# A change to a kernel

A Trainium2 kernel in Tile. Each change is traced through the code before it is run; then its result is given, and at the end why.

## The inputs

From the reference program:

~~~python
D_MODEL = 2048
BATCH = 1
SEQ = 512
DEPTH = 1
D_MIX = D_MODEL
GLA_WIDTH = D_MIX // 2
MLSTM_WIDTH = D_MIX - GLA_WIDTH
GLA_HEADS = 4
MLSTM_HEADS = 4
GLA_DV = GLA_WIDTH // GLA_HEADS
GLA_DK = GLA_DV // 2
MLSTM_DV = MLSTM_WIDTH // MLSTM_HEADS
MLSTM_DQK = MLSTM_DV // 2
GLA_QK = GLA_HEADS * GLA_DK
MLSTM_QK = MLSTM_HEADS * MLSTM_DQK
GLA_LOWRANK = 16
GLA_TAU = 16.0
CONV_WIDTH = 4
CHUNK = 64
D_FF = 4 * D_MODEL
ALPHA = (2.0 * DEPTH) ** 0.25
BETA = (8.0 * DEPTH) ** -0.25
LN_EPS = 1e-5
N_MOD = 6
SPLITS = (GLA_QK, GLA_QK, GLA_WIDTH, GLA_WIDTH, GLA_LOWRANK,
          MLSTM_QK, MLSTM_QK, MLSTM_WIDTH, MLSTM_WIDTH, MLSTM_HEADS, MLSTM_HEADS)
D_IN = sum(SPLITS)
kernel_name = "hybrid_gla_mlstm_deepnorm_adaln"
_first_inputs = setup_inputs
_narrow_inputs = setup_inputs
~~~

The reference program's inputs, by name, type and shape:

~~~text
x: float32 [1, 512, 2048]
c: float32 [1, 2048]
w_ada: float32 [1, 2048, 12288]
b_ada: float32 [1, 12288]
w_in: float32 [1, 2048, 6168]
gla_w_alpha_up: float32 [1, 16, 512]
gla_b_alpha: float32 [1, 512]
gla_norm_g: float32 [1, 1024]
mlstm_conv_w: float32 [1, 4, 1024]
mlstm_conv_b: float32 [1, 1024]
mlstm_b_i: float32 [1, 4]
mlstm_b_f: float32 [1, 4]
mlstm_norm_g: float32 [1, 1024]
w_out: float32 [1, 2048, 2048]
ln1_g: float32 [1, 2048]
ln1_b: float32 [1, 2048]
w_ff1: float32 [1, 2048, 8192]
w_ff2: float32 [1, 8192, 2048]
ln2_g: float32 [1, 2048]
ln2_b: float32 [1, 2048]
~~~

## The kernel

This version passes the check below. Parts that the changes do not touch are left out, as marked.

~~~python
import numpy as np
from contextlib import ExitStack
import concourse.bass as bass
import concourse.tile as tile
from concourse import mybir
from concourse.masks import make_identity
from concourse._compat import with_exitstack
F32 = mybir.dt.float32
F32R = mybir.dt.float32r
I32 = mybir.dt.int32
AF = mybir.ActivationFunctionType
ALU = mybir.AluOpType
PSUM = bass.MemoryType.PSUM
P = 128
S = 512
NT = S // P
D = 2048
KT = D // P
DFF = 4 * D
NH = 4
DV = 256
CB = 512
NCB = D // CB
ALPHA = 2.0 ** 0.25
EPS = 1e-5
RATE = 1.6
TB = 7
TAU = 16.0
QSCALE = 128.0 ** -0.5
GQ, GK, GV, GR, GA = 0, 512, 1024, 2048, 3072
MQ, MK, MV, MO, MI = 3088, 3600, 4112, 5136, 6160
MANUAL = {mybir.EngineType.DVE, mybir.EngineType.Activation}
# ... lines 33 to 38 left out
):
    nc = tc.nc
    V, A, T, G = nc.vector, nc.scalar, nc.tensor, nc.gpsimd
    const = ctx.enter_context(tc.tile_pool(name="const", bufs=1))
    uy = ctx.enter_context(tc.tile_pool(name="uy", bufs=KT))
    strm = ctx.enter_context(tc.tile_pool(name="strm", bufs=3))
    side = tc.alloc_tile_pool(name="side", bufs=1, side="right")
    psum = {}
    def psum_pools(n):
        psum["mm"] = tc.alloc_tile_pool(name=f"ps{n}", bufs=n, space=PSUM)
        psum["aux"] = tc.alloc_tile_pool(name=f"pa{n}", bufs=8 - n, space=PSUM)
    def psum_release():
        psum["aux"].release()
        psum["mm"].release()
    def mm_bank(name):
        return psum["mm"].tile([P, CB], F32, tag="mm", name=name)
    def aux_bank(name):
        return psum["aux"].tile([P, CB], F32, tag="aux", name=name)
    psum_pools(7)
    ident = const.tile([P, P], F32, name="ident")
    make_identity(nc, ident)
    ones = const.tile([P, P], F32, name="ones")
    G.memset(ones, 1.0)
    neghalf = const.tile([P, 16], F32, name="neghalf")
    G.memset(neghalf, -0.5)
    rows_c = const.tile([KT, P], F32, name="rows_c")
# ... lines 65 to 67 left out
    cs = const.tile([P, KT], F32, name="cs")
    A.activation(cs, ctp[:, :KT], AF.Silu)
    def load_cols(name, parts):
        n = sum(r for _, r in parts)
        rt = side.tile([n, P], F32, tag="rawb", bufs=3, name=name + "_r")
        at = 0
        for ap, r in parts:
            nc.sync.dma_start(rt[at:at + r, :], ap)
            at += r
        tp = aux_bank(name + "_p")
        T.transpose(tp[:, :n], rt, ident[:n, :n])
        ct = const.tile([P, n], F32, name=name + "_c")
        V.tensor_copy(ct, tp[:, :n])
        return ct
    def rows(ap):
        return ap.rearrange("o (j p) -> (o j) p", p=P)
    cA = load_cols("cA", [(rows(b_ada), 96)])
    mod = const.tile([P, 96], F32, name="mod")
    def split(hi, lo, src, eng=None):
        A.copy(hi, src)
        (eng or V).tensor_tensor(lo, src, hi, ALU.subtract)
    def raw_unit(src, r0, c0, n, name):
        raw = strm.tile([P, 2, CB], F32, tag="raw", bufs=3, name=name)
        nc.sync.dma_start(raw[:, :, :n],
                          src[r0:r0 + 2 * P, c0:c0 + n].rearrange("(t p) c -> p t c", p=P))
        return raw
    def w_unit(src, r0, c0, n, name, eng=None):
        raw = raw_unit(src, r0, c0, n, name + "r")
        hi = strm.tile([P, 2, CB], F32R, tag="hi", name=name + "h")
        lo = strm.tile([P, 2, CB], F32R, tag="lo", name=name + "l")
        split(hi[:, :, :n], lo[:, :, :n], raw[:, :, :n], eng)
        return hi, lo
    def ring_b(k, name):
        return side.tile([P, CB], F32, tag="rawb", bufs=3, name=name)
    def matvec(src, c0, scal, name, ring, dual=False):
        n = 2 if dual else 1
        acc = [side.tile([P, CB], F32, tag="aacc", bufs=2, name=f"{name}_{i}") for i in range(n)]
# ... lines 105 to 118 left out
    def to_cols(acc, name):
        mp = aux_bank(name)
        for i in range(4):
            T.matmul(mp[:, i:i + 1], lhsT=acc[:, i * P:(i + 1) * P], rhs=ones[:, 0:1],
                     start=True, stop=True)
        return mp[:, :4]
    def ada_block(v, b, ring=ring_b):
        acc = yield from matvec(w_ada, v * D + b * CB, lambda k: cs[:, k:k + 1], f"wa{v}_{b}",
                                ring, v == SC1)
        o = v * KT + b * 4
        V.tensor_tensor(mod[:, o:o + 4], to_cols(acc, f"mp{v}_{b}"), cA[:, o:o + 4], ALU.add)
        if v in (SC1, SC2):
            V.tensor_scalar(mod[:, o:o + 4], mod[:, o:o + 4], 1.0, None, ALU.add)
        yield
    def modc(v, k):
        return mod[:, v * KT + k:v * KT + k + 1]
    bqk = const.tile([P, 8], F32, name="bqk")
# ... lines 136 to 157 left out
    def bg_step(n=1):
        for _ in range(n):
            next(bg, None)
    credit = [0.0]
    def bg1(kp):
        credit[0] += RATE
        n = int(credit[0])
        credit[0] -= n
        bg_step(n)
    u_hi, u_lo = [None] * KT, [None] * KT
    def uy_tiles(k, name):
        h = uy.tile([P, S], F32R, tag="h", name=f"{name}h{k}")
        l = uy.tile([P, S], F32R, tag="l", name=f"{name}l{k}")
        return h, l
    def mm_T(bank, whi, wlo, t, j, k, act, last, tk=slice(0, S)):
        uh, ul = act[0][k][:, tk], act[1][k][:, tk]
        sl = slice(j * P, (j + 1) * P)
        T.matmul(bank, lhsT=whi[:, t, sl], rhs=uh, start=k == 0, stop=False)
        T.matmul(bank, lhsT=whi[:, t, sl], rhs=ul, start=False, stop=False)
        T.matmul(bank, lhsT=wlo[:, t, sl], rhs=uh, start=False, stop=k == last)
    def mm_N(bank, whi, wlo, t, tt, k, act, last):
        uh, ul = act[0][k], act[1][k]
        sl = slice(tt * P, (tt + 1) * P)
        T.matmul(bank, lhsT=uh[:, sl], rhs=whi[:, t, :], start=k == 0, stop=False)
        T.matmul(bank, lhsT=uh[:, sl], rhs=wlo[:, t, :], start=False, stop=False)
        T.matmul(bank, lhsT=ul[:, sl], rhs=whi[:, t, :], start=False, stop=k == last)
    def group_T(src, c0, name, act, step=None, n=CB, banks=None, tk=slice(0, S)):
        banks = banks or [mm_bank(f"{name}b{j}") for j in range(n // P)]
        for kp in range(KT // 2):
            hi, lo = w_unit(src, kp * 2 * P, c0, n, f"{name}w{kp}")
            for j in range(n // P):
                for t in range(2):
                    mm_T(banks[j][:, tk], hi, lo, t, j, 2 * kp + t, act, KT - 1, tk)
            if step:
                step(kp)
        return banks
    def group_N(src, r0, c0, nk, name, act, step=None, tts=range(NT), eng=None):
        banks = {tt: mm_bank(f"{name}b{tt}") for tt in tts}
        for kp in range(nk // 2):
            hi, lo = w_unit(src, r0 + kp * 2 * P, c0, CB, f"{name}w{kp}", eng)
            for tt in tts:
                for t in range(2):
                    mm_N(banks[tt], hi, lo, t, tt, 2 * kp + t, act, nk - 1)
            if step:
                step(kp)
        return banks
    ypool = tc.alloc_tile_pool(name="ypool", bufs=NT)
    mix = tc.alloc_tile_pool(name="mix", bufs=1)
    def tt2k(name, shape=(P, S)):
        return mix.tile(list(shape), F32, tag="t", bufs=TB, name=name)
    def ring_t(k, name):
        return tt2k(name) if k % 3 else ring_b(k, name)
    gq, gk = [], []
    first = [(GQ, 512), (GK, 384)]
# ... lines 212 to 228 left out
    for b in range(NCB):
        xb = ypool.tile([P, NT, CB], F32, tag="y", name=f"xb{b}")
        nc.sync.dma_start(xb, xr[:, :, b * CB:(b + 1) * CB])
        xbs.append(xb)
        for _ in ada_block(SC1, b, ring_t):
# ... lines 234 to 244 left out
    def shifts():
        for b in range(NCB):
            yield from ada_block(SH1, b, ring_t)
    sh = shifts()
    def sh_step(kp):
        for _ in range(1 if len(gk) < NH else 4):
            next(sh, None)
    def evac_qk(bank, name, scale=None, pad=0):
        o = mix.tile([P, 516], F32, tag="qk", bufs=8, name=name)
        if pad:
            G.memset(o[:, 0:pad], 0.0)
        if scale is None:
            A.copy(o[:, pad:pad + S], bank)
        else:
            A.activation(o[:, pad:pad + S], bank, AF.Copy, scale=scale)
        return o
# ... lines 261 to 275 left out
    def v_tiles(name):
        vt = [mix.tile([P, NH, 258], F32, tag="v", bufs=NT, name=f"{name}{t}") for t in range(NT)]
        for t in vt:
            G.memset(t[:, :, 256:258], 1.0)
        return vt
    def proj_v(c0, name, vt, gs, step, eng=None):
        for g in gs:
            banks = group_N(w_in, 0, c0 + g * CB, KT, f"{name}{g}", act_u, step, eng=eng)
            for tt in range(NT):
                A.copy(vt[tt][:, 2 * g:2 * g + 2, 0:DV],
                       banks[tt].rearrange("p (h d) -> p h d", d=DV))
    gv = v_tiles("gv")
    def u_step(kp):
        bg_step(5)
        if kp >= 5:
            for k in range(4 * (kp - 5), 4 * (kp - 4)):
                u_tile(k, "u", True)
    proj_v(GV, "gv", gv, (0,), sh_step)
    for _ in sh:
# ... lines 295 to 300 left out
    wg = strm.tile([P, 2, CB], F32, tag="raw", bufs=3, name="wg")
# ... lines 302 to 306 left out
    for half in range(2):
        ghi = strm.tile([P, 8, P], F32R, tag="hi", name=f"ghi{half}")
        glo = strm.tile([P, 8, P], F32R, tag="lo", name=f"glo{half}")
# ... lines 310 to 316 left out
    gall = mix.tile([P, S], F32, tag="row", bufs=3, name="gall")
    A.copy(gall, gbank)
    gaT = gall[:16]
    wal = mix.tile([16, S], F32, tag="row", bufs=3, name="wal")
    nc.scalar.dma_start(wal, w_alpha)
    bif = mix.tile([NH, 2], F32, name="bif")
# ... lines 323 to 327 left out
    y = [ypool.tile([P, D], F32, tag="y", name=f"y{t}") for t in range(NT)]
    maskbig = const.tile([P, P], F32, name="maskbig")
# ... lines 330 to 332 left out
    keep = const.tile([P, P], I32, name="keep")
# ... lines 334 to 338 left out
    for i in range(2):
        z = const.tile([P, P], F32, name=f"sT{i}")
        G.memset(z, 0.0)
        sTb.append(z)
    def log_sigmoid(z, name, shape=(P, S)):
        e = tt2k(name + "e", shape)
        A.activation(e, z, AF.Abs)
        A.activation(e, e, AF.Exp, scale=-1.0)
        A.activation(e, e, AF.Ln, bias=1.0)
        o = tt2k(name + "o", shape)
        V.scalar_tensor_tensor(o, z, 0.0, e, ALU.min, ALU.subtract)
        return o
    gss = mix.tile([P, NH, NT], F32, name="gss")
    grs = mix.tile([P, NH, NT], F32, name="grs")
    def gla_head(h):
        zb = aux_bank(f"z{h}")
        T.matmul(zb, lhsT=wal[:, h * P:(h + 1) * P], rhs=gaT, start=True, stop=True)
# ... lines 356 to 370 left out
        k3 = mix.tile([P, NT, 64], F32, tag="k3", bufs=1, name=f"k3_{h}")
        A.activation(q1, c64, AF.Exp)
        A.activation(k2, c64, AF.Exp, scale=-1.0)
        dec = mix.tile([P, NT], F32, tag="dec", bufs=2, name=f"dec{h}")
# ... lines 375 to 390 left out
        st = mix.tile([P, 258], F32, tag="st", bufs=4, name=f"gS{h}")
        for n in range(NT):
# ... lines 393 to 407 left out
            if n < NT - 1:
                kp = aux_bank(f"gkT{h}_{n}")
                T.transpose(kp[:, :P], k5[:, sl], ident)
                kn = mix.tile([P, P], F32, tag="kn", bufs=2, name=f"gkn{h}_{n}")
# ... lines 412 to 414 left out
                if n == 0:
                    V.tensor_copy(st[:, :DV], sb[:, :DV])
                else:
                    V.scalar_tensor_tensor(st[:, :DV], st[:, :DV], dec[:, n:n + 1], sb[:, :DV],
                                           ALU.mult, ALU.add)
# ... lines 420 to 430 left out
    for n in range(NT):
        sl = slice(n * P, n * P + P)
        V.tensor_tensor_scan(gc[:, sl], ones[:NH], lf[:, sl], 0.0, ALU.mult, ALU.add)
    V.tensor_tensor(mi, mi, gc, ALU.subtract)
    mrow = mix.tile([NH, S], F32, tag="row", bufs=3, name="mrow")
    wrow = mix.tile([NH, S], F32, tag="row", bufs=3, name="wrow")
    mprev = mix.tile([NH, NT], F32, name="mprev")
    V.memset(mprev[:, 0:1], 0.0)
    for n in range(NT):
        sl = slice(n * P, n * P + P)
        e = n * P + P - 1
        V.tensor_tensor_scan(mrow[:, sl], mi[:, sl], mi[:, sl], mprev[:, n:n + 1],
                             ALU.max, ALU.max)
        if n < NT - 1:
            V.tensor_tensor(mprev[:, n + 1:n + 2], gc[:, e:e + 1], mrow[:, e:e + 1], ALU.add)
# ... lines 446 to 448 left out
    acol = mix.tile([P, NT, NH], F32, name="acol")
    ecol = mix.tile([P, NT, NH], F32, name="ecol")
# ... lines 451 to 455 left out
    sel = mix.tile([NH, NH, P], F32, tag="row", bufs=3, name="sel")
# ... lines 457 to 459 left out
    mqk = []
    for g, c0 in enumerate((MQ, MK)):
        banks = group_T(w_in, c0, f"mqk{g}", act_u, bg1)
        for h in range(NH):
# ... lines 464 to 471 left out
            A.activation(xp[:, 0:S], o, AF.Silu)
            mqk.append(xp)
    mv = v_tiles("mv")
    proj_v(MV, "mv", mv, (0, 1), bg1)
    def mlstm_head(h):
        mb = aux_bank(f"mb{h}")
        T.matmul(mb, lhsT=sel[:, h, :], rhs=mrow, start=True, stop=True)
# ... lines 479 to 481 left out
        T.matmul(wb, lhsT=sel[:, h, :], rhs=wrow, start=True, stop=True)
        q, k = mqk[h], mqk[NH + h][:, :S]
        wl = mix.tile([P, NT], F32, tag="wl", bufs=2, name=f"wl{h}")
# ... lines 485 to 487 left out
        wk = mix.tile([P, NT], F32, tag="wk", bufs=2, name=f"wk{h}")
# ... lines 489 to 491 left out
        for n in range(NT):
            sl = slice(n * P, n * P + P)
            V.scalar_tensor_tensor(wt[:, sl], mbc[:, sl], acol[:, n, h:h + 1], maskbig,
                                   ALU.subtract, ALU.max)
        A.activation(wt, wt, AF.Exp, scale=-1.0)
        st = mix.tile([P, 258], F32, tag="st", bufs=4, name=f"mC{h}")
        hst = mix.tile([P, NT, 6], F32, tag="hst", bufs=2, name=f"hst{h}")
        hmv = mix.tile([P, NT, 2], F32, tag="hmv", bufs=2, name=f"hmv{h}")
        for n in range(NT):
            sl = slice(n * P, n * P + P)
            sp = aux_bank(f"ms{h}_{n}")
            T.matmul(sp[:, :P], lhsT=k[:, sl], rhs=q[:, sl], start=True, stop=True)
            sT = mix.tile([P, P], F32, tag="msT", bufs=2, name=f"msT{h}_{n}")
# ... lines 505 to 508 left out
            if n:
                T.matmul(ob[:, :DV + 1], lhsT=qw[:, sl], rhs=st[:, :DV + 1],
                         start=False, stop=True)
            dd = mix.tile([P, 1], F32, tag="dd", bufs=2, name=f"dd{h}_{n}")
            V.tensor_scalar(dd, ob[:, DV:DV + 1], -1.0, ecol[:, n, h:h + 1],
                            ALU.mult, ALU.max)
            V.tensor_tensor(dd, dd, ob[:, DV:DV + 1], ALU.max)
            V.reciprocal(dd, dd)
            yo = y[n][:, 1024 + h * DV:1024 + (h + 1) * DV]
# ... lines 518 to 520 left out
            if n < NT - 1:
                kp = aux_bank(f"mkT{h}_{n}")
                T.transpose(kp[:, :P], k[:, sl], ident)
                kn = mix.tile([P, P], F32, tag="kn", bufs=2, name=f"mkn{h}_{n}")
# ... lines 525 to 527 left out
                if n == 0:
                    V.tensor_copy(st[:, :DV + 1], sb[:, :DV + 1])
                else:
                    V.scalar_tensor_tensor(st[:, :DV + 1], st[:, :DV + 1], wl[:, n:n + 1],
                                           sb[:, :DV + 1], ALU.mult, ALU.add)
        hr = mix.tile([P, NT], F32, tag="hr", bufs=2, name=f"hr{h}")
# ... lines 534 to 540 left out
    for g in range(2):
        banks = group_N(w_in, 0, GR + g * CB, KT, f"gr{g}", act_u, bg1)
        for tt in range(NT):
            sg = tt2k(f"sr{g}_{tt}")
            A.activation(sg, banks[tt], AF.Silu)
            for i in range(2):
                h = 2 * g + i
                yo = y[tt][:, h * DV:(h + 1) * DV]
                V.scalar_tensor_tensor(yo, yo, grs[:, h, tt:tt + 1], sg[:, i * DV:(i + 1) * DV],
                                       ALU.mult, ALU.mult)
    y_hi, y_lo = [None] * KT, [None] * KT
    def yT(k):
        tp = aux_bank(f"yT{k}")
        for t in range(NT):
            T.transpose(tp[:, t * P:(t + 1) * P], y[t][:, k * P:(k + 1) * P], ident)
        gcol = glg_c[:, k:k + 1] if k < 8 else mlg_c[:, k - 8:k - 7]
        y_hi[k], y_lo[k] = uy_tiles(k, "y")
        A.activation(y_hi[k], tp, AF.Copy, scale=gcol)
        V.scalar_tensor_tensor(y_lo[k], tp, gcol, y_hi[k], ALU.mult, ALU.subtract)
    def mo_step(kp):
        bg1(kp)
        if kp % 2 == 1:
            for k in range(2 * kp - 2, 2 * kp + 2):
                if k < 12:
                    yT(k)
    for g in range(2):
        banks = group_N(w_in, 0, MO + g * CB, KT, f"mo{g}", act_u, mo_step if g else bg1)
        for tt in range(NT):
            sg = tt2k(f"so{g}_{tt}")
            A.activation(sg, banks[tt], AF.Sigmoid)
            yo = y[tt][:, 1024 + g * CB:1024 + (g + 1) * CB]
            V.tensor_tensor(yo, yo, sg, ALU.mult)
    for k in range(12, KT):
# ... lines 574 to 576 left out
    zp = ctx.enter_context(tc.tile_pool(name="zp", bufs=1))
    hdram = ctx.enter_context(tc.tile_pool(name="hdram", bufs=1, space=bass.MemoryType.DRAM))
    ob = tc.alloc_tile_pool(name="ob", bufs=24)
    ff = tc.alloc_tile_pool(name="ff2", bufs=1)
    def bcast_row(o, col0, name, bank, bs=range(NCB)):
        for b in bs:
            dg = ff.tile([P, CB], F32, tag="tmp", bufs=3, name=f"{name}d{b}")
            for i in range(4):
                k = col0 + 4 * b + i
                V.tensor_scalar(dg[:, i * P:(i + 1) * P], ident, mod[:, k:k + 1], None, ALU.mult)
            bk = bank(f"{name}{b}")
            T.matmul(bk, lhsT=ones, rhs=dg, start=True, stop=True)
            A.copy(o[b], bk)
    def layer_stats(st, name):
        mv_ = zp.tile([P, 2], F32, tag="lmv", bufs=4, name=name + "mv")
        V.bn_aggr(mv_, st)
        rs = zp.tile([P, 1], F32, tag="lrs", bufs=4, name=name + "rs")
        V.tensor_scalar(rs, mv_[:, 1:2], EPS, None, ALU.add)
        G.tensor_tensor(rs, rs, neghalf[:, :1], ALU.pow)
        return mv_[:, 0:1], rs
    g1b = [ob.tile([P, CB], F32, tag="s", name=f"g1b{b}") for b in range(NCB)]
    bcast_row(g1b, G1 * KT, "g1b", aux_bank)
    z = zp.tile([P, NCB, NT, CB], F32, name="z")
    st = zp.tile([P, NT, NCB, 6], F32, name="st")
    ab = zp.tile([P, 2, KT], F32, name="ab")
    def blk(b):
        return slice(b * CB, (b + 1) * CB)
    def cols(ap):
        return ap.rearrange("p (b c) -> p b c", c=CB)
    for t in range(NT):
        nc.scalar.dma_start(z[:, :, t, :], cols(x[t * P:(t + 1) * P, :]))
    def out_proj(b, tts):
        banks = group_N(w_out, 0, b * CB, KT, f"wo{b}_{tts[0]}", (y_hi, y_lo), bg1, tts)
        for tt in tts:
            tmp = ff.tile([P, CB], F32, tag="tmp", bufs=3, name=f"ot{b}_{tt}")
            zs = z[:, b, tt]
            V.tensor_tensor(tmp, banks[tt], g1b[b], ALU.mult)
            V.scalar_tensor_tensor(zs, zs, ALPHA, tmp, ALU.mult, ALU.add)
            V.bn_stats(st[:, tt, b, :], zs)
    HB = 256
    KP = KT // 2
    def quarter(pool, tag, name, **kw):
        return pool.tile([P, 2, HB], F32R, tag=tag, name=name, **kw)
    def split_q(q, src):
        split(q[:, 0], q[:, 1], src)
    ua = {}
    xd = hdram.tile([S, D], F32, name="xd")
    def norm1(half):
# ... lines 625 to 628 left out
        for k in range(KT):
            tp = aux_bank(f"zT{half}_{k}")
            for i, t in enumerate(tts):
                T.transpose(tp[:, i * P:(i + 1) * P],
                            z[:, k // 4, t, k % 4 * P:(k % 4 + 1) * P], ident)
            uf = uft(f"u2f{half}_{k}")
            A.activation(uf[:, :HB], tp[:, :HB], AF.Identity, bias=ab[:, 1, k:k + 1],
                         scale=ab[:, 0, k:k + 1])
            if half == 0:
                q = quarter(ob, "s", f"u1{k}")
            elif k % 2 == 0:
                q = quarter(pa21, "a21", f"u21{k}", bufs=KP)
            else:
                q = quarter(uy, "h", f"u22{k}")
            split_q(q, uf[:, :HB])
            ua[half, k] = q
        for t in tts:
            nc.scalar.dma_start(cols(xd[t * P:(t + 1) * P, :]), z[:, :, t])
    def uft(name):
        return ff.tile([P, CB], F32, tag="tmp", bufs=3, name=name)
    for b in range(NCB - 1):
        out_proj(b, list(range(NT)))
    out_proj(NCB - 1, [0, 1])
    while not mods_done:
        bg_step()
    V.tensor_tensor(ab[:, 0], l1g_c, mod[:, SC2 * KT:(SC2 + 1) * KT], ALU.mult)
    V.tensor_tensor(ab[:, 1], l1b_c, mod[:, SC2 * KT:(SC2 + 1) * KT], ALU.mult)
    V.tensor_tensor(ab[:, 1], ab[:, 1], mod[:, SH2 * KT:(SH2 + 1) * KT], ALU.add)
    out_proj(NCB - 1, [2, 3])
    for _ in bg:
        pass
    gp = aux_bank("g2p")
    T.transpose(gp[:KT, :P], mod[:, G2 * KT:(G2 + 1) * KT], ident)
    g2r = ff.tile([KT, P], F32, name="g2r")
    A.copy(g2r, gp[:KT, :P])
    g2d = hdram.tile([KT, P], F32, name="g2d")
    nc.scalar.dma_start(g2d, g2r)
    norm1(0)
    ff.release()
    side.release()
    pa21 = tc.alloc_tile_pool(name="pa21", bufs=1, side="right")
    hd = [hdram.tile([CB, S], F32, name=f"hd{n}") for n in range(DFF // CB)]
    def uft(name):
        return pa21.tile([P, HB], F32, tag="uf", bufs=2, name=name)
    def store_h(nb, j, h):
        nc.scalar.dma_start(hd[nb][j * P:(j + 2) * P, :].rearrange("(j p) t -> p j t", p=P),
                            h.rearrange("p (j t) -> p j t", j=2))
    def f1_units(nb, halves, banks, step=None):
        for kp in range(KP):
            hi, lo = w_unit(w_ff1, kp * 2 * P, nb * CB, CB, f"f1_{nb}_{halves[0]}_{kp}")
            for j in range(4):
                sl = slice(j * P, (j + 1) * P)
                for t in range(2):
                    for h in halves:
                        o = banks[j][:, h * HB:(h + 1) * HB]
                        q = ua[h, 2 * kp + t]
                        first = kp == 0 and t == 0 and h == halves[0]
                        last = kp == KP - 1 and t == 1 and h == halves[-1]
                        T.matmul(o, lhsT=hi[:, t, sl], rhs=q[:, 0], start=first, stop=False)
                        T.matmul(o, lhsT=hi[:, t, sl], rhs=q[:, 1], start=False, stop=False)
                        T.matmul(o, lhsT=lo[:, t, sl], rhs=q[:, 0], start=False, stop=last)
            if step:
                step(kp)
    zs_ = [z[:, b, 2 * i:2 * i + 2].rearrange("p t c -> p (t c)") for b in range(NCB) for i in range(2)]
    turn = {}
    def scratch(what, at, n):
        turn[what] = (turn.get(what, -1) + 1) % n
        return zs_[at + turn[what]]
    def f1_evac(nb, banks):
        for j in range(0, 4, 2):
            h = scratch("h", 0, 4)
            for t in range(2):
                A.activation(h[:, t * S:(t + 1) * S], banks[j + t], AF.Relu)
            A.activation(h, h, AF.Square)
            store_h(nb, j, h)
    def ln_rows(g_ap, b_ap, b, name, tag="raw"):
        gb = strm.tile([P, 2, CB], F32, tag=tag, bufs=3, name=name)
        for i, ap in enumerate((g_ap, b_ap)):
            nc.sync.dma_start(gb[:, i, :], ap[0:1, blk(b)].broadcast_to([P, CB]))
        return gb
    us = {}
    def sums(i):
        r = strm.tile([P, 4, HB], F32, tag="raw", bufs=3, name=f"sr{i}")
        a11, a12, a21, a22 = (r[:, j] for j in range(4))
        for j, q in enumerate((ua[0, 2 * i], ua[0, 2 * i + 1], ua[1, 2 * i], ua[1, 2 * i + 1])):
            V.tensor_tensor(r[:, j], q[:, 0], q[:, 1], ALU.add)
        V.tensor_tensor(a22, a21, a22, ALU.add)
# ... lines 716 to 723 left out
        us[i] = {1: ua[0, 2 * i], 2: ua[0, 2 * i + 1], 3: s4, 4: ua[1, 2 * i + 1],
                 5: s1, 6: s2, 7: s3}
    banks = [mm_bank(f"f1b{j}") for j in range(4)]
    f1_units(0, (0,), banks)
    norm1(1)
    f1_units(0, (1,), banks)
    f1_evac(0, banks)
    banks = [mm_bank(f"f1c{j}") for j in range(4)]
    f1_units(1, (0, 1), banks, sums)
    f1_evac(1, banks)
    psum_release()
    psf = tc.alloc_tile_pool(name="psf", bufs=8, space=PSUM)
    psum["mm"] = psf
    pa21.release()
    f1p = tc.alloc_tile_pool(name="f1p", bufs=1, side="right")
    def flat(t):
        return t.rearrange("p a b -> p (a b)")
    def f1_slot(name):
        return scratch("f1", 5, 3)
    def w_operands(src, r0, c0, name, between, f_slot):
        raw = flat(raw_unit(src, r0, c0, CB, name))
        b12, b11, b22, b21 = (raw[:, j * HB:(j + 1) * HB] for j in range(4))
        f = f_slot(name + "f")
        t3, n1, t2, t4 = (f[:, j * HB:(j + 1) * HB] for j in range(4))
        bh, bl = (f1p.tile([P, 3 * HB], F32R, tag=g, bufs=3, name=name + g) for g in ("bh", "bl"))
        th, tl = (flat(strm.tile([P, 2, CB], F32R, tag=g, name=name + g)) for g in ("hi", "lo"))
        A.copy(bh, raw[:, HB:])
        V.tensor_tensor(n1, b11, b12, ALU.subtract)
        V.tensor_tensor(t3, b22, b12, ALU.subtract)
        V.tensor_tensor(t2, b22, n1, ALU.add)
        V.tensor_tensor(t4, b21, t2, ALU.subtract)
        if between:
            between.pop(0)()
        A.copy(th, f)
        if between:
            between.pop(0)()
        V.tensor_tensor(bl, raw[:, HB:], bh, ALU.subtract)
        V.tensor_tensor(tl, f, th, ALU.subtract)
        def op(h, l, j):
            return h[:, j * HB:(j + 1) * HB], l[:, j * HB:(j + 1) * HB]
        return {1: op(bh, bl, 0), 3: op(bh, bl, 1), 2: op(bh, bl, 2),
                7: op(th, tl, 0), 5: op(th, tl, 1), 6: op(th, tl, 2), 4: op(th, tl, 3)}
    ORDER = (1, 2, 3, 7, 5, 6, 4)
    CHUNKS = ["SCSCSCSC", "SCSCSCSC", "SCSCSCSC", "SCSCSC"]
    SLOTS = ["hhhhlll", "hhll", "hhhllll", "hhll", "hhhhlll", "ssss", "sssssss", "ssll"]
    NS = 13
    def slot(g, name):
        if g in ("h", "l"):
            return uy.tile([P, S], F32R, tag=g, name=name)
        return ff3.tile([P, S], F32R, tag="s", bufs=NS, name=name)
    def halves(t):
        return t.rearrange("p (e t) -> p e t", e=2)
    def f_slot(name):
        if zfree:
            return scratch("f", 6, 2)
        return ff3.tile([P, 2 * CB], F32, tag="f", bufs=2, name=name)
    hraws = {}
    def h_raw(ft, place=None):
        if ft in hraws:
            return hraws.pop(ft)
        if place is None:
            raw = strm.tile([P, 2, S], F32, tag="raw", bufs=3, name=f"hr{ft}")
        else:
            raw = zs_[place].rearrange("p (t c) -> p t c", t=2)
        r0 = ft % 4 * P
        nc.sync.dma_start(raw, hd[ft // 4][r0:r0 + 2 * P, :].rearrange("(t p) c -> p t c", p=P))
        return raw
    def fetch(ft, place):
        hraws[ft] = h_raw(ft, place)
    def h_split(src, tags, name):
        h, l = (slot(g, f"{name}{e}") for e, g in enumerate(tags))
        split(h, l, src)
        return h, l
    def h_operands(kind, ft, tags):
        raw = h_raw(ft)
        a2 = h_split(raw[:, 1], tags[:2], f"ha{ft}")
        if kind == "C":
            return h_split(raw[:, 0], tags[2:], f"hb{ft}"), a2
        a1 = slot(tags[2], f"hb{ft}")
        split(a1[:, :HB], a1[:, HB:], raw[:, 0, :HB])
        f = f_slot(f"hf{ft}")
        s1, s2, s3, s4 = (f[:, j * HB:(j + 1) * HB] for j in range(4))
        a11, a21, a12, a22 = (raw[:, t, o:o + HB] for t in range(2) for o in (0, HB))
        V.tensor_tensor(s1, a21, a22, ALU.add)
        V.tensor_tensor(s2, s1, a11, ALU.subtract)
        V.tensor_tensor(s3, a11, a21, ALU.subtract)
        V.tensor_tensor(s4, a12, s2, ALU.subtract)
        s12 = h_split(f[:, :S], tags[3:5], f"hc{ft}")
        s34 = h_split(f[:, S:], tags[5:7], f"hd{ft}")
        def op(q, j):
            return tuple(t[:, j * HB:(j + 1) * HB] for t in q)
        return {1: (a1[:, :HB], a1[:, HB:]), 2: op(a2, 0), 4: op(a2, 1), 5: op(s12, 0),
                6: op(s12, 1), 7: op(s34, 0), 3: op(s34, 1)}
    def w_plain(r0, c0, name):
        raw = raw_unit(w_ff2, r0, c0, CB, name)
        hi, lo = (strm.tile([P, 2, CB], F32R, tag=g, name=name + g) for g in ("hi", "lo"))
        split(hi, lo, raw)
        return hi, lo
    units, ft = [], 0
    for c, kinds in enumerate(CHUNKS):
        for b in range(NCB):
            units += [(c, b, p, kind, ft + 2 * p) for p, kind in enumerate(kinds)]
        ft += 2 * len(kinds)
    tail = ft
    hops = {}
    def load(c, p):
        if c < len(CHUNKS) and p < len(CHUNKS[c]):
            ft = sum(2 * len(k) for k in CHUNKS[:c]) + 2 * p
            hops[ft] = h_operands(CHUNKS[c][p], ft, SLOTS[p])
    def prepare2(n):
        if n < len(units):
            c, b, p, kind, ft = units[n]
            name = f"f2_{b}_{ft}"
            if kind == "S":
                ahead.append(w_operands(w_ff2, ft * P, b * CB, name, waiting, f_slot))
            else:
                ahead.append(w_plain(ft * P, b * CB, name))
    zfree = [True]
    ahead, waiting = [], []
    def prepare(n):
        nb, i = divmod(n, KP)
        if nb < DFF // CB:
            ahead.append(w_operands(w_ff1, i * 2 * P, nb * CB, f"f1_{nb}_{i}", waiting, f1_slot))
        else:
            prepare2(n - DFF // CB * KP)
    LOOK = 2
# ... lines 850 to 853 left out
    for nb in range(2, DFF // CB):
        pb = {m: psf.tile([P, 2, HB], F32, tag="mm", name=f"fp{nb}_{m}") for m in ORDER}
        for i in range(KP):
            prepare(nb * KP + i + LOOK)
            ops = ahead.pop(0)
            for m in ORDER:
                (wh, wl), q = ops[m], us[i][m]
                for j in range(2):
                    o, sl = pb[m][:, j], slice(j * P, (j + 1) * P)
                    T.matmul(o, lhsT=wh[:, sl], rhs=q[:, 0], start=i == 0 and j == 0, stop=False)
                    T.matmul(o, lhsT=wh[:, sl], rhs=q[:, 1], start=False, stop=False)
                    T.matmul(o, lhsT=wl[:, sl], rhs=q[:, 0], start=False,
                             stop=i == KP - 1 and j == 1)
            if nb == DFF // CB - 1 and i in (2, 3, 5, 6):
                load(0, (2, 3, 5, 6).index(i))
                if i < 5:
                    fetch(2 * i, i - 2)
        g1, g2 = (scratch("h", 0, 4) for _ in range(2))
        h1, h2 = (g.rearrange("p (j t) -> p j t", j=2) for g in (g1, g2))
        pu = scratch("pu", 4, 1).rearrange("p (e j t) -> p e j t", e=2, j=2)
        p1, u2 = pu[:, 0], pu[:, 1]
        lo_, hi_ = slice(0, HB), slice(HB, S)
        A.copy(p1, pb[1])
        A.copy(h2[:, :, lo_], pb[3])
        V.tensor_tensor(h1[:, :, lo_], p1, pb[2], ALU.add)
        V.tensor_tensor(u2, p1, pb[6], ALU.add)
        V.tensor_tensor(p1, u2, pb[7], ALU.add)
        V.tensor_tensor(u2, u2, pb[5], ALU.subtract)
        V.tensor_tensor(h2[:, :, hi_], p1, pb[5], ALU.subtract)
        V.tensor_tensor(h2[:, :, lo_], h2[:, :, lo_], u2, ALU.add)
        V.tensor_tensor(h1[:, :, hi_], p1, pb[4], ALU.add)
        def relu(gs=(g2, g1)):
            for g in gs:
                A.activation(g, g, AF.Relu)
        def square(nb=nb, gs=(g2, g1)):
            for g, j in zip(gs, (0, 2)):
                A.activation(g, g, AF.Square)
                store_h(nb, j, g)
        waiting += [relu, square]
    ob.release()
    ff3 = ctx.enter_context(tc.tile_pool(name="ff3", bufs=1))
    g2b = [ff3.tile([P, CB], F32, name=f"g2b{b}") for b in range(NCB)]
    g2row = g2d.rearrange("(o j) p -> o (j p)", o=1)
    for b in range(NCB):
        nc.sync.dma_start(g2b[b], g2row[0:1, blk(b)].broadcast_to([P, CB]))
    def x2_block(n, b):
        if b == 3:
            zfree.clear()
        nc.sync.dma_start(z[:, b], xd[:, blk(b)].rearrange("(t p) c -> p t c", p=P))
        gb = ln_rows(ln1_g, ln1_b, b, f"ln1r{b}")
        def part(t):
            V.tensor_tensor(z[:, b, t], z[:, b, t], gb[:, 0, :], ALU.mult)
            V.tensor_tensor(z[:, b, t], z[:, b, t], gb[:, 1, :], ALU.add)
        for t in range(NT):
            at(n + t, lambda t=t: part(t))
    def seven(pb, ops, hq, first, last):
        for m in ORDER:
            (wh, wl), (qh, ql) = ops[m], hq[m]
            alone = m in (1, 5, 6, 7)
            for j in range(2):
                o, sl = pb[m][:, j], slice(j * P, (j + 1) * P)
                T.matmul(o, lhsT=qh[:, sl], rhs=wh, start=first and j == 0, stop=False)
                T.matmul(o, lhsT=qh[:, sl], rhs=wl, start=False, stop=False)
                T.matmul(o, lhsT=ql[:, sl], rhs=wh, start=False,
                         stop=last and alone and j == 1)
    def plain(pb, ops, hq, first, last):
        hi, lo = ops
        for t in range(2):
            qh, ql = hq[t]
            for tt in range(NT):
                sl = slice(tt * P, (tt + 1) * P)
                for e in range(2):
                    m = (2, 3, 4, 8)[tt // 2 * 2 + e]
                    o, cl = pb[m][:, tt % 2], slice((1 - e) * HB, (2 - e) * HB)
                    end = last and t == 1 and tt % 2 == 1
                    T.matmul(o, lhsT=qh[:, sl], rhs=hi[:, t, cl],
                             start=first and m == 8 and t == 0 and tt % 2 == 0, stop=False)
                    T.matmul(o, lhsT=qh[:, sl], rhs=lo[:, t, cl], start=False, stop=False)
                    T.matmul(o, lhsT=ql[:, sl], rhs=hi[:, t, cl], start=False, stop=end)
    def f2_tmp(name):
        return ff3.tile([P, 2, HB], F32, tag="tmp", bufs=4, name=name)
    jobs = {}
    def at(n, fn):
        jobs.setdefault(n, []).append(fn)
    def evac1(pb, q, name):
        p1, u2, u3, c22 = (f2_tmp(f"{name}{j}") for j in range(4))
        A.copy(p1, pb[1])
        V.tensor_tensor(u2, p1, pb[6], ALU.add)
        V.tensor_tensor(u3, u2, pb[7], ALU.add)
        V.tensor_tensor(u2, u2, pb[5], ALU.subtract)
        V.tensor_tensor(c22, u3, pb[5], ALU.subtract)
        q += [p1, u2, u3, c22]
    def evac2(pb, q):
        for t, m in zip(q, (2, 3, 4, 8)):
            V.tensor_tensor(t, t, pb[m], ALU.add)
    def evac3(q, c, b, i):
        hi, e = i // 2, i % 2
        cl = slice((1 - e) * HB, (2 - e) * HB)
        zs = z[:, b, 2 * hi:2 * hi + 2, cl]
        V.tensor_tensor(q[i], q[i], g2b[b][:, cl].unsqueeze(1).broadcast_to([P, 2, HB]), ALU.mult)
        V.scalar_tensor_tensor(zs, zs, 1.0 if c else ALPHA, q[i], ALU.mult, ALU.add)
    for n, (c, b, p, kind, ft) in enumerate(units):
        kinds = CHUNKS[c]
        ns, np_ = kinds.rindex("S"), len(kinds)
        if p == 0:
            pb = {m: psf.tile([P, 2, HB], F32, tag="mm", name=f"gp{c}_{b}_{m}")
                  for m in ORDER + (8,)}
            q = []
            if c == 0:
                at(n + 2, lambda n=n, b=b: x2_block(n + 3, b))
                if b == 0:
                    for i, place in zip(range(4, len(kinds)), (4, 5, 2, 3)):
                        at(n + i // 6 * 3, lambda i=i, place=place: fetch(2 * i, place))
                    for i in range(4, len(kinds)):
                        at(n + i - 3, lambda i=i: load(0, i))
                    relu, square = waiting
                    waiting.clear()
                    at(n + 1, relu)
                    at(n + 2, square)
            if b == NCB - 1:
                for i in range(len(kinds)):
                    at(n + 2 + i * 3 // 2, lambda c=c, i=i: load(c + 1, i))
        for fn in jobs.pop(n, ()) if n < 3 else ():
            fn()
        prepare2(n + LOOK)
        for fn in jobs.pop(n, ()):
            fn()
        first = p == 0 or kind == "C" and "C" not in kinds[:p]
        (seven if kind == "S" else plain)(pb, ahead.pop(0), hops[ft], first,
                                          p == (ns if kind == "S" else np_ - 1))
        if p == max(ns, np_ - 2):
            evac1(pb, q, f"fq{c}_{b}_")
        if p == np_ - 1:
            evac2(pb, q)
            for i in range(4):
                at(n + 1 + i, lambda q=q, c=c, b=b, i=i: evac3(q, c, b, i))
    for n in sorted(jobs):
        for fn in jobs.pop(n):
            fn()
    region.__exit__(None, None, None)
    act = ([], [])
    for i in range(2):
        for h, l in h_operands("C", tail + 2 * i, "ssss"):
            act[0].append(h)
            act[1].append(l)
    w2 = {}
    for b in range(NCB):
        for i in range(2):
            raw = raw_unit(w_ff2, (tail + 2 * i) * P, b * CB, CB, f"wl{b}_{i}")
            for t in range(2):
                V.tensor_tensor(raw[:, t, :], raw[:, t, :], g2b[b], ALU.mult)
                w2[b, 2 * i + t] = h_split(raw[:, t, :], "hl", f"wl{b}_{i}_{t}_")
    gbs = [ln_rows(ln2_g, ln2_b, b, f"ln2r{b}", "hi" if b < 2 else "lo") for b in range(NCB)]
    for t in range(NT):
        sl = slice(t * P, (t + 1) * P)
        for b in range(NCB):
            bank = mm_bank(f"fl{t}_{b}")
            for k in range(4):
                wh, wl_ = w2[b, k]
                hh, hl = act[0][k][:, sl], act[1][k][:, sl]
                T.matmul(bank, lhsT=hh, rhs=wh, start=k == 0, stop=False)
                T.matmul(bank, lhsT=hh, rhs=wl_, start=False, stop=False)
                T.matmul(bank, lhsT=hl, rhs=wh, start=False, stop=k == 3)
            zs = z[:, b, t]
            V.tensor_tensor(zs, zs, bank, ALU.add)
            V.bn_stats(st[:, t, b, :], zs)
        mu, rs = layer_stats(st[:, t], f"l2_{t}")
        nm = zp.tile([P, 1], F32, tag="lnm", bufs=4, name=f"nm{t}")
        V.tensor_scalar(nm, mu, rs, -1.0, ALU.mult, ALU.mult)
        for b in range(NCB):
            zs = z[:, b, t]
            if b % 2 == 0:
                V.scalar_tensor_tensor(zs, zs, mu, gbs[b][:, 0, :], ALU.subtract, ALU.mult)
                V.scalar_tensor_tensor(zs, zs, rs, gbs[b][:, 1, :], ALU.mult, ALU.add)
            else:
                A.activation(zs, zs, AF.Identity, bias=nm, scale=rs)
                V.tensor_tensor(zs, zs, gbs[b][:, 0, :], ALU.mult)
                G.tensor_tensor(zs, zs, gbs[b][:, 1, :], ALU.add)
            nc.sync.dma_start(out[t * P:(t + 1) * P, blk(b)], zs)
    f1p.release()
    psf.release()
_INS = ["x", "c", "w_ada", "b_ada", "w_in", "gla_w_alpha_up", "gla_b_alpha", "gla_norm_g",
        "mlstm_conv_w", "mlstm_conv_b", "mlstm_b_i", "mlstm_b_f", "mlstm_norm_g", "w_out",
        "ln1_g", "ln1_b", "w_ff1", "w_ff2", "ln2_g", "ln2_b"]
_DROP = ("x", "w_ada", "w_in", "gla_w_alpha_up", "mlstm_conv_w", "w_out", "w_ff1", "w_ff2")
def kernel(**inputs):
    import concourse.bacc as bacc
    from concourse.bass_utils import run_bass_kernel_spmd
    nc = bacc.Bacc("TRN2", target_bir_lowering=False, num_devices=1)
    arrays, args = {}, []
    for name in _INS:
# ... lines 1045 to 1048 left out
        args.append(nc.dram_tensor(f"in_{name}_dram", a.shape, mybir.dt.from_np(a.dtype),
                                   kind="ExternalInput").ap())
    args.append(nc.dram_tensor("out_0_dram", (S, D), F32, kind="ExternalOutput").ap())
    with tile.TileContext(nc) as tc:
# ... lines 1053 to 1056 left out
~~~

## The check

Each version is built for the chip and then run in the instruction-level simulator with its race detector on. The run must end, and the outputs must be finite and agree with the reference within bounds. A version can fail by a data race, a semaphore race, a deadlock, NaN or inf, wrong values, a read of memory that it has not written, or a refusal by the build. The simulator fills memory that was never written with NaN and refuses most reads of bytes that still belong to an earlier tile. Tile gives a tile its slot at its first write; tiles of one tag take their slots in the order in which the code first writes them, while other ready work may be reordered; a deadlock over slots is found when the kernel is built.

## Change 1, to the kernel above

~~~diff
--- before.py
+++ after.py
@@ -764,9 +764,22 @@
         return {1: op(bh, bl, 0), 3: op(bh, bl, 1), 2: op(bh, bl, 2),
                 7: op(th, tl, 0), 5: op(th, tl, 1), 6: op(th, tl, 2), 4: op(th, tl, 3)}
     ORDER = (1, 2, 3, 7, 5, 6, 4)
-    CHUNKS = ["SCSCSCSC", "SCSCSCSC", "SCSCSCSC", "SCSCSC"]
-    SLOTS = ["hhhhlll", "hhll", "hhhllll", "hhll", "hhhhlll", "ssss", "sssssss", "ssll"]
-    NS = 13
+    def assign(kinds):
+        free, out, odd = {"h": 16, "l": 16, "s": NS}, [], False
+        for kind in kinds:
+            want = ("hhhhlll", "hhhllll")[odd] if kind == "S" else "hhll"
+            odd ^= kind == "S"
+            if want.count("h") > free["h"] or want.count("l") > free["l"]:
+                n = len(want)
+                want = ("s" * min(n, free["s"]) + "h" * free["h"] + "l" * free["l"])[:n]
+            for g in want:
+                free[g] -= 1
+            assert min(free.values()) >= 0
+            out.append(want)
+        return out
+    NS = 17
+    CHUNKS = ["SCSCSCSC", "SCSSCSSC", "SCSSCSSC", "CCCCCC"]
+    SLOTS = [assign(kinds) for kinds in CHUNKS]
     def slot(g, name):
         if g in ("h", "l"):
             return uy.tile([P, S], F32R, tag=g, name=name)
@@ -829,7 +842,7 @@
     def load(c, p):
         if c < len(CHUNKS) and p < len(CHUNKS[c]):
             ft = sum(2 * len(k) for k in CHUNKS[:c]) + 2 * p
-            hops[ft] = h_operands(CHUNKS[c][p], ft, SLOTS[p])
+            hops[ft] = h_operands(CHUNKS[c][p], ft, SLOTS[c][p])
     def prepare2(n):
         if n < len(units):
             c, b, p, kind, ft = units[n]
@@ -892,44 +905,45 @@
         waiting += [relu, square]
     ob.release()
     ff3 = ctx.enter_context(tc.tile_pool(name="ff3", bufs=1))
-    g2b = [ff3.tile([P, CB], F32, name=f"g2b{b}") for b in range(NCB)]
-    g2row = g2d.rearrange("(o j) p -> o (j p)", o=1)
-    for b in range(NCB):
-        nc.sync.dma_start(g2b[b], g2row[0:1, blk(b)].broadcast_to([P, CB]))
-    def x2_block(n, b):
-        if b == 3:
-            zfree.clear()
-        nc.sync.dma_start(z[:, b], xd[:, blk(b)].rearrange("(t p) c -> p t c", p=P))
-        gb = ln_rows(ln1_g, ln1_b, b, f"ln1r{b}")
-        def part(t):
-            V.tensor_tensor(z[:, b, t], z[:, b, t], gb[:, 0, :], ALU.mult)
-            V.tensor_tensor(z[:, b, t], z[:, b, t], gb[:, 1, :], ALU.add)
+    def f3_slot(name):
+        return ff3.tile([P, S], F32, tag="s", bufs=NS, name=name)
+    def last_load(b, x2):
         for t in range(NT):
-            at(n + t, lambda t=t: part(t))
+            x2.append(f3_slot(f"x2_{b}_{t}"))
+            nc.sync.dma_start(x2[t], xd[t * P:(t + 1) * P, blk(b)])
+    def last_x2(x2, gb, t):
+        V.tensor_tensor(x2[t], x2[t], gb[:, 0, :], ALU.mult)
+        V.tensor_tensor(x2[t], x2[t], gb[:, 1, :], ALU.add)
+    def last_z(b, x2, t):
+        zs = z[:, b, t]
+        V.tensor_tensor(zs, zs, g2b[b], ALU.mult)
+        V.scalar_tensor_tensor(zs, x2[t], ALPHA, zs, ALU.mult, ALU.add)
     def seven(pb, ops, hq, first, last):
         for m in ORDER:
             (wh, wl), (qh, ql) = ops[m], hq[m]
-            alone = m in (1, 5, 6, 7)
             for j in range(2):
                 o, sl = pb[m][:, j], slice(j * P, (j + 1) * P)
-                T.matmul(o, lhsT=qh[:, sl], rhs=wh, start=first and j == 0, stop=False)
+                T.matmul(o, lhsT=qh[:, sl], rhs=wh, start=first(m) and j == 0, stop=False)
                 T.matmul(o, lhsT=qh[:, sl], rhs=wl, start=False, stop=False)
-                T.matmul(o, lhsT=ql[:, sl], rhs=wh, start=False,
-                         stop=last and alone and j == 1)
+                T.matmul(o, lhsT=ql[:, sl], rhs=wh, start=False, stop=last(m) and j == 1)
     def plain(pb, ops, hq, first, last):
         hi, lo = ops
         for t in range(2):
             qh, ql = hq[t]
             for tt in range(NT):
-                sl = slice(tt * P, (tt + 1) * P)
+                sl, j = slice(tt * P, (tt + 1) * P), tt % 2
                 for e in range(2):
                     m = (2, 3, 4, 8)[tt // 2 * 2 + e]
-                    o, cl = pb[m][:, tt % 2], slice((1 - e) * HB, (2 - e) * HB)
-                    end = last and t == 1 and tt % 2 == 1
+                    o, cl = pb[m][:, j], slice((1 - e) * HB, (2 - e) * HB)
                     T.matmul(o, lhsT=qh[:, sl], rhs=hi[:, t, cl],
-                             start=first and m == 8 and t == 0 and tt % 2 == 0, stop=False)
+                             start=first(m) and t == 0 and j == 0, stop=False)
                     T.matmul(o, lhsT=qh[:, sl], rhs=lo[:, t, cl], start=False, stop=False)
-                    T.matmul(o, lhsT=ql[:, sl], rhs=hi[:, t, cl], start=False, stop=end)
+                    T.matmul(o, lhsT=ql[:, sl], rhs=hi[:, t, cl], start=False,
+                             stop=last(m) and t == 1 and j == 1)
+    def uses(kinds):
+        of = {m: "S" for m in (1, 5, 6, 7)} | {m: "SC" for m in (2, 3, 4)} | {8: "C"}
+        at_ = {m: [p for p, kind in enumerate(kinds) if kind in of[m]] for m in of}
+        return {m: (a[0], a[-1]) for m, a in at_.items()}
     def f2_tmp(name):
         return ff3.tile([P, 2, HB], F32, tag="tmp", bufs=4, name=name)
     jobs = {}
@@ -943,33 +957,45 @@
         V.tensor_tensor(u2, u2, pb[5], ALU.subtract)
         V.tensor_tensor(c22, u3, pb[5], ALU.subtract)
         q += [p1, u2, u3, c22]
-    def evac2(pb, q):
-        for t, m in zip(q, (2, 3, 4, 8)):
-            V.tensor_tensor(t, t, pb[m], ALU.add)
-    def evac3(q, c, b, i):
+    def quad(b, i):
         hi, e = i // 2, i % 2
-        cl = slice((1 - e) * HB, (2 - e) * HB)
-        zs = z[:, b, 2 * hi:2 * hi + 2, cl]
-        V.tensor_tensor(q[i], q[i], g2b[b][:, cl].unsqueeze(1).broadcast_to([P, 2, HB]), ALU.mult)
-        V.scalar_tensor_tensor(zs, zs, 1.0 if c else ALPHA, q[i], ALU.mult, ALU.add)
+        return z[:, b, 2 * hi:2 * hi + 2, (1 - e) * HB:(2 - e) * HB]
+    def evac2(pb, q, c, b):
+        for i, m in enumerate((2, 3, 4, 8)):
+            V.tensor_tensor(quad(b, i) if c == 0 else q[i], q[i], pb[m], ALU.add)
+    def evac3(q, b, i):
+        V.tensor_tensor(quad(b, i), quad(b, i), q[i], ALU.add)
+    g2b, g2row = [], g2d.rearrange("(o j) p -> o (j p)", o=1)
     for n, (c, b, p, kind, ft) in enumerate(units):
         kinds = CHUNKS[c]
-        ns, np_ = kinds.rindex("S"), len(kinds)
+        mixed, np_ = "S" in kinds, len(kinds)
         if p == 0:
-            pb = {m: psf.tile([P, 2, HB], F32, tag="mm", name=f"gp{c}_{b}_{m}")
-                  for m in ORDER + (8,)}
+            if mixed:
+                pb = {m: psf.tile([P, 2, HB], F32, tag="mm", name=f"gp{c}_{b}_{m}")
+                      for m in ORDER + (8,)}
+            else:
+                pb = [mm_bank(f"gp{c}_{b}_{t}") for t in range(NT)]
+                if b == 0:
+                    for i in range(NCB):
+                        g2b.append(f3_slot(f"g2b{i}"))
+                        nc.sync.dma_start(g2b[i], g2row[0:1, blk(i)].broadcast_to([P, CB]))
+                x2, gb = [], []
+                last_load(b, x2)
+                at(n + 1, lambda b=b, gb=gb: gb.append(ln_rows(ln1_g, ln1_b, b, f"ln1r{b}")))
+                for t in range(NT):
+                    at(n + 2 + t, lambda x2=x2, gb=gb, t=t: last_x2(x2, gb[0], t))
             q = []
-            if c == 0:
-                at(n + 2, lambda n=n, b=b: x2_block(n + 3, b))
-                if b == 0:
-                    for i, place in zip(range(4, len(kinds)), (4, 5, 2, 3)):
-                        at(n + i // 6 * 3, lambda i=i, place=place: fetch(2 * i, place))
-                    for i in range(4, len(kinds)):
-                        at(n + i - 3, lambda i=i: load(0, i))
-                    relu, square = waiting
-                    waiting.clear()
-                    at(n + 1, relu)
-                    at(n + 2, square)
+            if c == 0 and b == 0:
+                for i, place in zip(range(4, np_), (4, 5, 2, 3)):
+                    at(n + i // 6 * 3, lambda i=i, place=place: fetch(2 * i, place))
+                for i in range(4, np_):
+                    at(n + i - 3, lambda i=i: load(0, i))
+                relu, square = waiting
+                waiting.clear()
+                at(n + 1, relu)
+                at(n + 2, square)
+            if c == 0 and b == NCB - 1:
+                zfree.clear()
             if b == NCB - 1:
                 for i in range(len(kinds)):
                     at(n + 2 + i * 3 // 2, lambda c=c, i=i: load(c + 1, i))
@@ -978,15 +1004,30 @@
         prepare2(n + LOOK)
         for fn in jobs.pop(n, ()):
             fn()
-        first = p == 0 or kind == "C" and "C" not in kinds[:p]
-        (seven if kind == "S" else plain)(pb, ahead.pop(0), hops[ft], first,
-                                          p == (ns if kind == "S" else np_ - 1))
-        if p == max(ns, np_ - 2):
-            evac1(pb, q, f"fq{c}_{b}_")
-        if p == np_ - 1:
-            evac2(pb, q)
-            for i in range(4):
-                at(n + 1 + i, lambda q=q, c=c, b=b, i=i: evac3(q, c, b, i))
+        if mixed:
+            use = uses(kinds)
+            (seven if kind == "S" else plain)(pb, ahead.pop(0), hops[ft],
+                                              lambda m: use[m][0] == p, lambda m: use[m][1] == p)
+            if p == max(kinds.rindex("S"), np_ - 2):
+                evac1(pb, q, f"fq{c}_{b}_")
+            if p == np_ - 1:
+                evac2(pb, q, c, b)
+                for i in range(4 if c else 0):
+                    at(n + 1 + i, lambda q=q, b=b, i=i: evac3(q, b, i))
+        else:
+            hi, lo = ahead.pop(0)
+            for tt in range(NT):
+                for t in range(2):
+                    sl = slice(tt * P, (tt + 1) * P)
+                    (uh, ul), first, last = hops[ft][t], p + t == 0, p == np_ - 1 and t == 1
+                    T.matmul(pb[tt], lhsT=uh[:, sl], rhs=hi[:, t], start=first, stop=False)
+                    T.matmul(pb[tt], lhsT=uh[:, sl], rhs=lo[:, t], start=False, stop=False)
+                    T.matmul(pb[tt], lhsT=ul[:, sl], rhs=hi[:, t], start=False, stop=last)
+            if p == np_ - 1:
+                for tt in range(NT):
+                    V.tensor_tensor(z[:, b, tt], z[:, b, tt], pb[tt], ALU.add)
+                for t in range(NT):
+                    at(n + 1 + t, lambda b=b, x2=x2, t=t: last_z(b, x2, t))
     for n in sorted(jobs):
         for fn in jobs.pop(n):
             fn()
~~~

### Trace

1. The hunks in order.
 - `assign` builds per-chunk slot strings for tags h, l and s. `NS` goes from 13 to 17, and `CHUNKS` changes its kinds.
 - `load` indexes `SLOTS[c][p]`.
 - The fixed `g2b` tiles and `x2_block` go. `f3_slot`, `last_load`, `last_x2` and `last_z` arrive.
 - `seven` and `plain` take `first(m)` and `last(m)`, and `uses` computes them.
 - `evac2` writes `z` directly when `c == 0`; `evac3` only adds.
 - The unit loop gains a four-bank branch for chunk 3, and `zfree.clear()` moves.

2. Slot strings by hand, with 16 h, 16 l and 17 s.
 - Chunk 0: hhhhlll leaves 12/13, hhll 10/11, hhhllll 7/7, hhll 5/5, hhhhlll 1/2. Then ssss (s 13), sssssss (s 6), ssss (s 2).
 - Chunks 1 and 2, SCSSCSSC: 12/13, 10/11, 7/7, then hhhhlll 3/4, hhll 1/2, s×7 (s 10), s×7 (s 3). The last C is `"sss" + "h" + "ll"` cut to `sssh`, leaving h 0, l 2, s 0.
 - Chunk 3 takes six hhll.
 The assert holds throughout. `h_operands` for kind C slices `tags[:2]` and `tags[2:]`, so `sssh` gives ss and sh, and `slot` handles each letter.

3. Space in `ff3`. Before: s 13×2 KiB, f 2×4, tmp 4×2, g2b 4×2, which is 50 KiB. After: 17×2 + 8 + 8 is also 50 KiB. F32 and F32R tiles of tag s are both 2 KiB.

4. Can the tighter slots deadlock at a chunk change? `load(c + 1, i)` falls at n+2+i*3//2, that is m = 2, 3, 5, 6, 8, 9, 11, 12 of the last block.
 - Chunk 0 to 1, starting h 1, l 2: unit 0 frees 4/3, and load 0 leaves 1/2. Unit 1 serves load 1 (1/2). Unit 2 gives 4/6, and load 2 leaves 1/2. Load 3 needs 4/3 at m=6; units 3 and 4 are emitted by then and give 7/7.
 - Chunk 1 to 2, starting h 0, l 2: the strings are equal, so old unit i supplies exactly what load i takes. Unit 3 precedes m=6; units 5, 6 and 7 precede m = 9, 11 and 12.
 - Every release comes from matmuls written earlier, whose weights were prepared two units ahead. Load 7 at m=12 precedes its use at m=15. No cycle forms.

5. Loads before `ff3` exists: `load(0, ...)` for p = 0 to 3 in the last `nb` uses only h and l, the same strings as before. The first s write is `load(0, 5)` at unit 2, after `ff3` is opened.

6. Weight staging with adjacent S units: `bh` and `bl` have three buffers and LOOK is 2, so units n, n+1 and n+2 fit, as in the all-S f1 loop. The f tiles end at their splits.

7. PSUM flags. For SCSCSCSC, `uses` gives m in (1,5,6,7) the range (0,6), m in (2,3,4) the range (0,7), and m=8 the range (1,7). For SCSSCSSC the S positions are 0, 2, 3, 5, 6 and the C positions 1, 4, 7, giving the same pairs.
 In `plain`, `start` fires for m=8 at p=1, t=0, tt=2. The j=1 half then meets cleared bits and overwrites; the Trainium skill's PSUM page says `first_mm` clears the whole 2 KiB bank on the written quadrants. Banks 2, 3 and 4 start in `seven` at p=0, j=0. The lambdas are called within the same iteration, so late binding does no harm.

8. `evac1` runs at p = max(6, 6) = 6, after banks 1, 5, 6 and 7 receive their last matmul at p=6. `evac2` at p=7 follows the last C. Each vector instruction there has at most one PSUM input.

9. Is `z` still scratch when `evac2` overwrites it? In chunk 0, block b is written at units 7, 15, 23 and 31.
 - Block 0 is `zs_` 0 and 1: relu and square finish in code at units 1 and 2, and its fetched tiles were read earlier.
 - Block 1 is 2 and 3: fetched at unit 3 and consumed by loads at 3 and 4.
 - Block 2 is 4 and 5: fetched at unit 0 and read at 1 and 2.
 - Block 3 is 6 and 7: used by `f_slot` until `prepare2(25)` at unit 23; `zfree.clear()` runs at unit 24, before `prepare2(26)`.
 All are views of the tile `z`, so Tile orders the accesses. `quad` for i = 0 to 3 covers both token pairs and both column halves, so every byte is rewritten.

10. Algebra. Formerly z = ALPHA·x2 + Σ chunk·g2b. Now chunk 0 stores its raw sum, `evac3` adds chunks 1 and 2, and chunk 3 adds its banks. Then `last_z` forms z·g2b + ALPHA·x2. The tail still scales its weights by `g2b[b]` and adds afterwards. Chunk lengths stay 8, 8, 8, 6, so `tail` is 60. The totals agree.

11. Chunk 3 branch. `hops[ft][t]` is a (high, low) pair, row block t first, matching `hi[:, t]`. Start is at p=0, t=0 and stop at p=5, t=1, per bank of [128, 512]. `mm_bank` resolves to `psf`, since `psum["mm"] = psf`.

12. New names and lifetimes. `g2b` is filled at c=3, b=0 and first read by `last_z` at n+6 onward. `last_x2` t runs at n+2 to n+5, after `gb.append` at n+1; `last_z` at n+6+t follows. `xd` blocks [128, 512] match x2, and z's column layout is the same. `evac3` for chunk 2 block 3 runs at units 96 to 99, well before block 3 of chunk 3.
 Peak s use: g2b 4 + x2 8 = 12; at the tail 4 + 4 + 8 = 16, within 17. At unit 96 chunk 2's s tiles have all had their last matmul written.

13. Could `gb` jam the three `raw` slots? It is held from n+1 to n+5 and freed by vector work that needs only earlier DMAs, so the other two slots keep cycling. The tail needs 16 h and 16 l for `w2`, all freed by chunk 3.

14. Lines 850 to 853, which include the set-up of the region closed by `region.__exit__`, are left out.

15. No fault was found. The riskiest new access is `evac2` writing `quad(b, i)` over former scratch in `z`; the early `zfree.clear()` and the shared tile `z` close it. Next is the exact slot fit of chunks 1 and 2, closed by the release counts in step 4. The forecast is that the version passes.

Verdict before the run: it passes the check (chance of passing: 85 in 100).

### Result

The version passed the check.

## Why change 1 passed

A near version read memory that it had not written, or went out of bounds:

~~~text
RuntimeError: Attempt to read data for psum tensor gp0_0_2_15573 (id: 416) accessed memory that's potentially conflicting with
  - fp14_4_14585 (line 868, id: 407)
~~~

From that version to this one (the hunks that bear on the fault; one other is left out):

~~~diff
--- before.py
+++ after.py
@@ -778,6 +778,6 @@
             out.append(want)
         return out
-    NS = 13
-    CHUNKS = ["CSCCSCCC", "SCSCSCSC", "SCSCSCSC", "SCSCSC"]
+    NS = 17
+    CHUNKS = ["SCSCSCSC", "SCSSCSSC", "SCSSCSSC", "CCCCCC"]
     SLOTS = [assign(kinds) for kinds in CHUNKS]
     def slot(g, name):
@@ -906,28 +906,25 @@
     ob.release()
     ff3 = ctx.enter_context(tc.tile_pool(name="ff3", bufs=1))
-    g2b = [ff3.tile([P, CB], F32, name=f"g2b{b}") for b in range(NCB)]
-    g2row = g2d.rearrange("(o j) p -> o (j p)", o=1)
-    for b in range(NCB):
-        nc.sync.dma_start(g2b[b], g2row[0:1, blk(b)].broadcast_to([P, CB]))
-    def x2_block(n, b):
-        if b == 3:
-            zfree.clear()
-        nc.sync.dma_start(z[:, b], xd[:, blk(b)].rearrange("(t p) c -> p t c", p=P))
-        gb = ln_rows(ln1_g, ln1_b, b, f"ln1r{b}")
-        def part(t):
-            V.tensor_tensor(z[:, b, t], z[:, b, t], gb[:, 0, :], ALU.mult)
-            V.tensor_tensor(z[:, b, t], z[:, b, t], gb[:, 1, :], ALU.add)
+    def f3_slot(name):
+        return ff3.tile([P, S], F32, tag="s", bufs=NS, name=name)
+    def last_load(b, x2):
         for t in range(NT):
-            at(n + t, lambda t=t: part(t))
+            x2.append(f3_slot(f"x2_{b}_{t}"))
+            nc.sync.dma_start(x2[t], xd[t * P:(t + 1) * P, blk(b)])
+    def last_x2(x2, gb, t):
+        V.tensor_tensor(x2[t], x2[t], gb[:, 0, :], ALU.mult)
+        V.tensor_tensor(x2[t], x2[t], gb[:, 1, :], ALU.add)
+    def last_z(b, x2, t):
+        zs = z[:, b, t]
+        V.tensor_tensor(zs, zs, g2b[b], ALU.mult)
+        V.scalar_tensor_tensor(zs, x2[t], ALPHA, zs, ALU.mult, ALU.add)
     def seven(pb, ops, hq, first, last):
         for m in ORDER:
             (wh, wl), (qh, ql) = ops[m], hq[m]
-            alone = m in (1, 5, 6, 7)
             for j in range(2):
                 o, sl = pb[m][:, j], slice(j * P, (j + 1) * P)
-                T.matmul(o, lhsT=qh[:, sl], rhs=wh, start=first and j == 0, stop=False)
+                T.matmul(o, lhsT=qh[:, sl], rhs=wh, start=first(m) and j == 0, stop=False)
                 T.matmul(o, lhsT=qh[:, sl], rhs=wl, start=False, stop=False)
-                T.matmul(o, lhsT=ql[:, sl], rhs=wh, start=False,
-                         stop=last and alone and j == 1)
+                T.matmul(o, lhsT=ql[:, sl], rhs=wh, start=False, stop=last(m) and j == 1)
     def plain(pb, ops, hq, first, last):
         hi, lo = ops
@@ -935,13 +932,17 @@
             qh, ql = hq[t]
             for tt in range(NT):
-                sl = slice(tt * P, (tt + 1) * P)
+                sl, j = slice(tt * P, (tt + 1) * P), tt % 2
                 for e in range(2):
                     m = (2, 3, 4, 8)[tt // 2 * 2 + e]
-                    o, cl = pb[m][:, tt % 2], slice((1 - e) * HB, (2 - e) * HB)
-                    end = last and t == 1 and tt % 2 == 1
+                    o, cl = pb[m][:, j], slice((1 - e) * HB, (2 - e) * HB)
                     T.matmul(o, lhsT=qh[:, sl], rhs=hi[:, t, cl],
-                             start=first and m == 8 and t == 0 and tt % 2 == 0, stop=False)
+                             start=first(m) and t == 0 and j == 0, stop=False)
                     T.matmul(o, lhsT=qh[:, sl], rhs=lo[:, t, cl], start=False, stop=False)
-                    T.matmul(o, lhsT=ql[:, sl], rhs=hi[:, t, cl], start=False, stop=end)
+                    T.matmul(o, lhsT=ql[:, sl], rhs=hi[:, t, cl], start=False,
+                             stop=last(m) and t == 1 and j == 1)
+    def uses(kinds):
+        of = {m: "S" for m in (1, 5, 6, 7)} | {m: "SC" for m in (2, 3, 4)} | {8: "C"}
+        at_ = {m: [p for p, kind in enumerate(kinds) if kind in of[m]] for m in of}
+        return {m: (a[0], a[-1]) for m, a in at_.items()}
     def f2_tmp(name):
         return ff3.tile([P, 2, HB], F32, tag="tmp", bufs=4, name=name)
@@ -992,13 +1005,28 @@
         for fn in jobs.pop(n, ()):
             fn()
-        first = p == 0 or kind == "C" and "C" not in kinds[:p]
-        (seven if kind == "S" else plain)(pb, ahead.pop(0), hops[ft], first,
-                                          p == (ns if kind == "S" else np_ - 1))
-        if p == max(ns, np_ - 2):
-            evac1(pb, q, f"fq{c}_{b}_")
-        if p == np_ - 1:
-            evac2(pb, q)
-            for i in range(4):
-                at(n + 1 + i, lambda q=q, c=c, b=b, i=i: evac3(q, c, b, i))
+        if mixed:
+            use = uses(kinds)
+            (seven if kind == "S" else plain)(pb, ahead.pop(0), hops[ft],
+                                              lambda m: use[m][0] == p, lambda m: use[m][1] == p)
+            if p == max(kinds.rindex("S"), np_ - 2):
+                evac1(pb, q, f"fq{c}_{b}_")
+            if p == np_ - 1:
+                evac2(pb, q, c, b)
+                for i in range(4 if c else 0):
+                    at(n + 1 + i, lambda q=q, b=b, i=i: evac3(q, b, i))
+        else:
+            hi, lo = ahead.pop(0)
+            for tt in range(NT):
+                for t in range(2):
+                    sl = slice(tt * P, (tt + 1) * P)
+                    (uh, ul), first, last = hops[ft][t], p + t == 0, p == np_ - 1 and t == 1
+                    T.matmul(pb[tt], lhsT=uh[:, sl], rhs=hi[:, t], start=first, stop=False)
+                    T.matmul(pb[tt], lhsT=uh[:, sl], rhs=lo[:, t], start=False, stop=False)
+                    T.matmul(pb[tt], lhsT=ul[:, sl], rhs=hi[:, t], start=False, stop=last)
+            if p == np_ - 1:
+                for tt in range(NT):
+                    V.tensor_tensor(z[:, b, tt], z[:, b, tt], pb[tt], ALU.add)
+                for t in range(NT):
+                    at(n + 1 + t, lambda b=b, x2=x2, t=t: last_z(b, x2, t))
     for n in sorted(jobs):
         for fn in jobs.pop(n):
~~~

The easiest break was the first matmul into a reused `psf` bank. The rule is the skill's PSUM page: a matmul without `first_mm` adds where the written bit is set. Here `T.matmul(o, lhsT=qh[:, sl], rhs=wh, start=first(m) and j == 0, stop=False)`, the matching `start=first(m) and t == 0 and j == 0` in `plain`, and `lambda m: use[m][0] == p` start each bank at its own first unit. For `SCSSCSSC`, banks 1 to 7 start at p=0 and bank 8 at p=1.

The near version had `"CSCCSCCC"` with the old flags. At p=0 its kind is C, and `start=first and m == 8` starts bank 8 alone. At p=1 the S unit gets `first` false. So banks 1 to 7 never start. The first matmul into `gp0_0_2` reads what `fp14_4` left, which is the pair that the message names.

The earlier passing kernel held those lines too; its chunks all begin with S, so p=0 started banks 1 to 7 and the first C started bank 8. In this version every mixed chunk also begins with S, so the order alone would suffice with the old flags (not run). The all-C chunk has its own branch, with `first` at `p + t == 0`.

On a chip. No chip run of this version is shown, and a pass in the simulator leaves that open.

The trace in hindsight. The forecast was right, and step 7 decided it: it derives the start unit of every bank in the mixed chunks; step 11 does so for the all-C chunk.

Step 9 is false in "Block 0 is `zs_` 0 and 1: relu and square finish in code at units 1 and 2". Each `nb` takes two of four h places, even `nb` 0 and 1, odd 2 and 3; the last, 15, holds `zs_` 2 and 3, block 1. Their fetch at unit 3 follows the square, and the overwrite comes at unit 15.

Step 9 also says "until `prepare2(25)` at unit 23"; unit 25 is C and takes `w_plain`, so the last such call is `prepare2(24)` at unit 22.

Step 4 leaves out chunk 2 to 3. The result settles its deadlock doubt. Step 14 rests on left-out lines.

To carry over. When a change reorders unit kinds that share accumulation banks, find for each bank the first matmul that writes it in every order, and check that it alone carries `start` for that bank, on the quadrants it writes, until the sums there are complete.
